# A change to a kernel

A Trainium2 kernel in raw Bass. Each change is traced through the code before it is run; then its result is given, and at the end why.

## The inputs

From the reference program:

~~~python
D_MODEL = 1024
BATCH = 1
SEQ = 512
DEPTH = 2
N_MIXERS = 2
N_GLA_LAYERS = (DEPTH + 1) // 2
N_SGU_LAYERS = DEPTH // 2
GLA_HEADS = 4
GLA_DK = D_MODEL // 2
GLA_DV = D_MODEL
GLA_HK = GLA_DK // GLA_HEADS
GLA_HV = GLA_DV // GLA_HEADS
GLA_GATE_RANK = 16
GLA_TAU = 16.0
GLA_CHUNK = 64
GLA_IN = 2 * GLA_DK + 2 * GLA_DV + GLA_GATE_RANK
SGU_WIDTH = 2 * D_MODEL
SGU_GROUPS = 8
SGU_GC = SGU_WIDTH // SGU_GROUPS
SGU_CHUNK = 128
MOE_GROUPS = 4
MOE_EXPERTS_PER_GROUP = 4
MOE_N_EXPERTS = MOE_GROUPS * MOE_EXPERTS_PER_GROUP
MOE_TOP_K = 2
MOE_FF = D_MODEL // 2
PLE_DIM = 256
NORM_EPS = 1e-6
kernel_name = 'hybrid_gla_sgu_hmoe_ple'
_drawn_inputs = setup_inputs
def setup_inputs(seed: int = 0) -> dict:
    key = jax.random.key(seed)
    ks = jax.random.split(key, 26)
    def nrm(k, shape, scale):
        return jax.random.normal(k, shape, jnp.float32) * scale
    def gain(k, shape):
        return 1.0 + 0.02 * jax.random.normal(k, shape, jnp.float32)
    NA, NB, L, D = N_GLA_LAYERS, N_SGU_LAYERS, DEPTH, D_MODEL
    return {
        'x': nrm(ks[0], (BATCH, SEQ, D), 1.0),
        'p': nrm(ks[1], (DEPTH, BATCH, SEQ, PLE_DIM), 1.0),
        'gla_w_in': nrm(ks[2], (NA, D, GLA_IN), D ** -0.5),
        'gla_w_gate_up': nrm(ks[3], (NA, GLA_GATE_RANK, GLA_DK), GLA_GATE_RANK ** -0.5),
        'gla_b_gate': nrm(ks[4], (NA, GLA_DK), 0.1),
        'gla_g_head': gain(ks[5], (NA, GLA_DV)),
        'gla_w_out': nrm(ks[6], (NA, GLA_DV, D), GLA_DV ** -0.5),
        'sgu_w_in': nrm(ks[7], (NB, D, 2 * SGU_WIDTH), D ** -0.5),
        'sgu_ln_g': gain(ks[8], (NB, SGU_WIDTH)),
        'sgu_ln_b': nrm(ks[9], (NB, SGU_WIDTH), 0.02),
        'sgu_w_s': nrm(ks[10], (NB, SGU_GROUPS, SGU_CHUNK, SGU_CHUNK), 0.5 * SGU_CHUNK ** -0.5),
        'sgu_b_s': gain(ks[11], (NB, SGU_GROUPS, SGU_CHUNK)),
        'sgu_w_out': nrm(ks[12], (NB, SGU_WIDTH, D), SGU_WIDTH ** -0.5),
        'norm_mix_g': gain(ks[13], (L, D)),
        'norm_ffn_g': gain(ks[14], (L, D)),
        'norm_ple_g': gain(ks[15], (L, D)),
        'moe_w_route_group': nrm(ks[16], (L, D, MOE_GROUPS), D ** -0.5),
        'moe_b_route_group': nrm(ks[17], (L, MOE_GROUPS), 0.01),
        'moe_w_route_expert': nrm(ks[18], (L, D, MOE_GROUPS, MOE_EXPERTS_PER_GROUP), D ** -0.5),
        'moe_b_route_expert': nrm(ks[19], (L, MOE_GROUPS, MOE_EXPERTS_PER_GROUP), 0.01),
        'moe_w_gate': nrm(ks[20], (L, MOE_N_EXPERTS, D, MOE_FF), D ** -0.5),
        'moe_w_up': nrm(ks[21], (L, MOE_N_EXPERTS, D, MOE_FF), D ** -0.5),
        'moe_w_down': nrm(ks[22], (L, MOE_N_EXPERTS, MOE_FF, D), MOE_FF ** -0.5),
        'ple_w_up': nrm(ks[23], (L, PLE_DIM, D), PLE_DIM ** -0.5),
        'ple_w_gate': nrm(ks[24], (L, D, D), D ** -0.5),
        'final_norm_g': gain(ks[25], (D,)),
    }
def setup_inputs(seed=0):
    import zlib
    import numpy as np
    out = dict(_drawn_inputs(seed))
    spreads = {}
    factors = {'gla_g_head': 2.861,
     'sgu_ln_g': 47.367,
     'sgu_ln_b': 52.59,
     'sgu_b_s': 20.109,
     'norm_ple_g': 44.892,
     'moe_b_route_group': 27.298,
     'moe_b_route_expert': 15.216,
     'final_norm_g': 7.861,
     'norm_ffn_g': 3.085}
    for name, (base, spread) in spreads.items():
        noise = np.random.default_rng([zlib.crc32(name.encode()), seed]).standard_normal(out[name].shape)
        drawn = base * np.exp(spread * noise) if base else spread * noise
        out[name] = jnp.asarray(drawn.astype(out[name].dtype))
    for name, factor in factors.items():
        out[name] = (out[name] * factor).astype(out[name].dtype)
    return out
~~~

## The kernel

This version passes the check below. Parts that the changes do not touch are left out, as marked.

~~~python
from contextlib import ExitStack
import concourse.bass as bass
from concourse import mybir
F32 = mybir.dt.float32
F32R = mybir.dt.float32r
I32 = mybir.dt.int32
ACT = mybir.ActivationFunctionType
ALU = mybir.AluOpType
AX = mybir.AxisListType
P = 128
D = 1024
SEQ = 512
NT = SEQ // P
KD = D // P
UNIT = 2048
RAW = 3
# ... lines 17 to 19 left out
HV = D // HEADS
CHUNK = 64
TAU = 16.0
EXPERTS = 16
PER_EXPERT = 6
# ... lines 25 to 31 stand in the diff
UP = [16, 141]
MOE = [17, 142]
PG = [113, 238]
SV = [117 + 2 * c for c in range(4)]
# ... lines 36 to 52 stand in the diff
            return (on or stack).enter_context(nc.sbuf_tensor(name, shape, dt))
        def sem(name):
# ... lines 55 to 58 left out
        XTH = sb("XTH", [P, KD, SEQ], F32R)
        XTL = sb("XTL", [P, KD, SEQ], F32R)
        H = sb("H", [P, NT, D])
# ... lines 62 to 71 stand in the diff
        w_tok = sb("w_tok", [P, 2, NT])
        slot_rows = sb("slot_rows", [P, ROUNDS * EXPERTS], I32)
# ... lines 74 to 80 stand in the diff
        before = con[:, C_BEFORE:C_BEFORE + P]
        chunk_mask = con[:, C_CHUNK:C_CHUNK + P]
# ... lines 83 to 90 stand in the diff
            E3 = sb("E3", [P, HEADS, SEQ], on=r1)
            VG = sb("VG", [P, NT, D], on=r1)
            SR = sb("SR", [P, NT, D], on=r1)
# ... lines 94 to 97 left out
        with ExitStack() as r1b:
            sb("skip_E", [P, 3, HEADS * SEQ], on=r1b)
            WAH = sb("WAH", [P, KD, P], F32R, on=r1b)
            WAL = sb("WAL", [P, KD, P], F32R, on=r1b)
            sb("skip_SR", [P, 2 * D], on=r1b)
# ... lines 103 to 109 stand in the diff
            UT = sb("UT", [P, NT, 512], on=r2)
            WST = sb("WST", [P, 8, P], on=r2)
            lnG = sb("lnG", [P, D], on=r2)
            lnB = sb("lnB", [P, D], on=r2)
            vsum = sb("vsum", [P, NT, 4], on=r2)
            vst = sb("vst", [P, 5, NT], on=r2)
        with ExitStack() as r3:
            PU = sb("PU", [P, NT, D], on=r3)
            junk3 = sb("junk3", [P, D], on=r3)
# ... lines 119 to 121 left out
            with ExitStack() as r3e:
                XG = sb("XG", [P, D], on=r3e)
                SG = sb("SG", [P, 512], on=r3e)
                AG = sb("AG", [P, 512], on=r3e)
                ATH = sb("ATH", [P, 4, P], F32R, on=r3e)
                ATL = sb("ATL", [P, 4, P], F32R, on=r3e)
                Y = sb("Y", [P, D], on=r3e)
            Y2 = sb("Y2", [P, 2, 2 * D], on=r3)
            lg = sb("lg", [P, NT, 20], on=r3)
# ... lines 131 to 155 stand in the diff
        hn_stored = [sem(f"hn_stored{b}") for b in range(2)]
# ... lines 157 to 169 left out
        def wait_tile(eng, block, last_unit, j):
            if j < 3:
                eng.wait_ge(S["tile_done"], 3 * dense_order.index(block) + j + 1)
            else:
                eng.wait_ge(S["unit_used"], last_unit + 1)
        def mm3(pe, dst, ah, al, bh, bl, start, stop):
            pe.matmul(dst, ah, bh, start=start, stop=False)
            pe.matmul(dst, ah, bl, start=False, stop=False)
            return pe.matmul(dst, al, bh, start=False, stop=stop)
        block = stack.enter_context(nc.Block())
        @block.sync
# ... lines 181 to 189 stand in the diff
            for u in range(RAW):
                sp.dma_start(raw[:, u, :], weight_stream[u]).then_inc(raw_loaded[u], 16)
            turns = UNITS // RAW
            with sp.Fori(1, turns) as n:
                for s in range(RAW):
                    src = weight_stream[bass.ds(n * RAW + s, 1)].rearrange("u p f -> p (u f)")
                    sp.wait_ge(S["lo_ready"], n * RAW + s - RAW + 1)
                    sp.dma_start(raw[:, s, :], src).then_inc(raw_loaded[s], 16)
# ... lines 198 to 259 left out
        def _(pe):
# ... lines 261 to 274 left out
            def dense(name, u0, base, n_xt, free, feature_major=False):
                for half in range(2):
# ... lines 277 to 281 left out
                    for j in range(4):
# ... lines 283 to 297 left out
                        if j == 3:
                            last.then_inc(S["unit_used"], 1)
# ... lines 300 to 304 left out
                return lambda j: wait_freed(pe, name, j)
# ... lines 306 to 312 stand in the diff
            last.then_inc(S["a_done"], 1)
# ... lines 314 to 343 left out
            for t in range(NT):
# ... lines 345 to 362 left out
                for h in range(HEADS):
                    dst = ps[ob + h // 2][:, (h % 2) * HV:(h % 2 + 1) * HV]
# ... lines 365 to 373 left out
                last.then_inc(S["o_done"], 1)
            transposes(1, 0, lambda t, k: SR[:, t, k * P:(k + 1) * P],
                       lambda t: pe.wait_ge(S["o_gated"], max(t + 1, 3 if t == 1 else 0)))
# ... lines 377 to 389 stand in the diff
                pe.wait_ge(S["lo_ready"], u + 1)
                for c in range(2):
                    for t in range(NT):
# ... lines 393 to 400 left out
                        else:
                            last.then_inc(S["up_done"], 1)
                pe.wait_ge(S["mask16_ready"], layer + 1)
# ... lines 404 to 409 left out
                    last = pe.matmul(ps[7][:, 64:80], ones, M[:, t, :], start=t == 0, stop=t == NT - 1)
# ... lines 411 to 416 stand in the diff
                for half in range(2):
# ... lines 418 to 513 left out
            transposes(4, 0, hn, rows(3))
            dense("sv0", SV[0], 4, 4, after("pg01"))
            dense("sv1", SV[1], 0, 4, xt_free(4))
            dense("sv2", SV[2], 4, 4, after("sv0"))
# ... lines 518 to 524 stand in the diff
                    else:
                        pe.wait_ge(S["prod_done"], 8 * (c - 1) + 2 * t + 2)
# ... lines 527 to 555 left out
        def _(act):
            split = Splitter(act, True)
            steps = [0]
            def link(ins):
                steps[0] += 1
                ins.then_inc(S["act_chain"], 1)
                act.wait_ge(S["act_chain"], steps[0])
# ... lines 563 to 569 left out
            def high(n, base, t):
                for half in range(2):
                    act.wait_ge(S["xt_pe"], 8 * n + 2 * t + half + 1)
                    src = ps[base + 2 * (t % 2) + half][:, :].rearrange("p (k s) -> p k s", k=4)
# ... lines 574 to 582 left out
            def dense_out(name, u0, base, body):
                split.to(u0 + AHEAD)
                split.to(u0 + 1 + AHEAD)
# ... lines 586 to 596 stand in the diff
            act.wait_ge(S["a_done"], 1)
            act.activation(aT[:, :], ps[4][:, :], ACT.Copy).then_inc(S["a_copied"], 1)
            def softplus(h):
                act.wait_ge(S["z_done"], h + 1)
                bias = small[:, S_BG + h:S_BG + h + 1]
# ... lines 602 to 634 left out
            for t in range(NT):
                act.wait_ge(S["o_done"], t + 1)
                if t:
                    act.wait_ge(S["o_gated"], t)
                ob = 2 if t % 2 == 0 else 6
                for h in range(HEADS):
                    src = ps[ob + h // 2][:, (h % 2) * HV:(h % 2 + 1) * HV]
                    link(act.activation(o_junk[:, :], src, ACT.Square, accum_out=oss[:, 0, h:h + 1]))
                act.activation(oss[:, 1, :], oss[:, 0, :], ACT.Sqrt, bias=EPS, scale=1.0 / HV).then_inc(S["o_root"], 1)
            for t in range(NT):
                high(1, 0, t)
            split.to(GO0 + 1 + AHEAD)
            split.to(GO1 + 1 + AHEAD)
            def split_p(layer):
# ... lines 649 to 654 stand in the diff
                def up(c, t):
                    if c == 1 and t == NT - 1:
                        act.wait_ge(S["unit_used"], UP[layer] + 1)
                    else:
                        act.wait_ge(S["up_done"], 7 * layer + 4 * c + t + 1)
# ... lines 660 to 738 left out
            def ple(layer, n, m):
                norm_phase(n, 4, m, lambda t: act.wait_ge(S["combined"], 4 * layer + t + 1), junk3[:, :])
                for c in range(2):
                    def body(j, bank, c=c):
                        if c == 1:
# ... lines 744 to 749 stand in the diff
            moe(0)
            ple(0, 3, 2)
            norm_phase(4, 0, 3, lambda t: act.wait_ge(S["ple_added"], 4 + t + 1), junk3[:, :])
# ... lines 753 to 764 left out
            for c in range(4):
                def gelu_u(j, bank, c=c):
                    if c:
                        act.wait_ge(S["prod_done"], 8 * (c - 1) + 2 * j + 2)
                    return act.activation(UT[:, j, :], bank[:, :], ACT.Gelu_apprx_tanh)
                dense_out(f"su{c}", SU[c], 4, gelu_u)
            for half in range(2):
                for t in range(NT):
                    high(5 + half, 4 if half == 0 else 0, t)
# ... lines 774 to 779 stand in the diff
            moe(1)
            ple(1, 8, 5)
            for t in range(NT):
                stat(6, t, lambda t: act.wait_ge(S["ple_added"], 12 + t + 1), junk3[:, :])
        @block.vector
        def _(dve):
            split = Splitter(dve, False)
            steps = [0]
            def link(ins):
                steps[0] += 1
                ins.then_inc(S["dve_chain"], 1)
                dve.wait_ge(S["dve_chain"], steps[0])
# ... lines 792 to 807 left out
            def low(n, base, t):
                for half in range(2):
                    dve.wait_ge(S["xt_hi"], 8 * n + 2 * t + half + 1)
                    src = ps[base + 2 * (t % 2) + half][:, :].rearrange("p (k s) -> p k s", k=4)
                    at = (slice(None), slice(4 * half, 4 * half + 4), slice(t * P, (t + 1) * P))
# ... lines 813 to 820 left out
            def add_out(name, u0, base, c):
                split.to(u0 + AHEAD)
                split.to(u0 + 1 + AHEAD)
                for j in range(4):
# ... lines 825 to 836 stand in the diff
            for h in range(HEADS):
                bias = small[:, S_BG + h:S_BG + h + 1]
# ... lines 839 to 842 left out
                dve.tensor_tensor(E2[:, h, :], E2[:, h, :], E1[:, h, :], ALU.subtract).then_inc(S["z_read"], 1)
# ... lines 844 to 871 left out
            dve.wait_ge(S["gain_loaded"], 32)
            for t in range(NT):
                wait_freed(dve, "r1", t)
                dve.tensor_tensor(SR[:, t, :], SR[:, t, :], gain[:, :], ALU.mult).then_inc(S["sr_scaled"], 1)
            def mask(t):
                dve.wait_ge(S["score_done"], t + 1)
                if t >= 2:
                    dve.wait_ge(S["o_done"], t - 1)
# ... lines 880 to 885 stand in the diff
                    mask(t + 1)
                for c in range(2):
# ... lines 888 to 890 left out
                    dve.wait_ge(S["kv_done"], n + 1)
                    if n:
                        dve.wait_ge(S["state_ready"], n)
# ... lines 894 to 907 left out
                for h in range(HEADS):
                    at = SR[:, t, h * HV:(h + 1) * HV]
                    last = dve.scalar_tensor_tensor(out=at, in0=ps[ob + h // 2][:, (h % 2) * HV:(h % 2 + 1) * HV],
                                                    scalar=oss[:, 2, h:h + 1], in1=at, op0=ALU.mult, op1=ALU.mult)
                last.then_inc(S["o_gated"], 1)
                dve.wait_ge(S["o_gated"], t + 1)
# ... lines 914 to 919 stand in the diff
                dve.tensor_tensor(pTL[:, :, :], pT[:, :, :], pTH[:, :, :], ALU.subtract).then_inc(S["pt_lo"], 1)
            def route(layer):
                split.to(UP[layer] + AHEAD)
                L4 = [P, NT, 4]
                dve.wait_ge(S["router_done"], layer + 1)
# ... lines 925 to 949 left out
                dve.tensor_tensor(r1t[:, 2, :], r1t[:, 5, :], r1t[:, 4, :], ALU.subtract).then_inc(S["exp_in"], 1)
                link(dve.tensor_tensor(v44(1), chosen, r4[:, 4, :, :].unsqueeze(2).broadcast_to(L16), ALU.mult))
                link(dve.tensor_tensor(v44(3), chosen, r4[:, 6, :, :].unsqueeze(2).broadcast_to(L16), ALU.mult))
                dve.tensor_tensor(r16[:, 2, :, :], r16[:, 1, :, :], r16[:, 3, :, :], ALU.add)\
                    .then_inc(S["mask16_ready"], 1)
                dve.wait_ge(S["exp_out"], 2 * layer + 2)
                link(dve.tensor_reduce(r1t[:, 6, :], r4[:, 1, :, :], AX.X, ALU.add))
                link(dve.tensor_scalar(r1t[:, 7, :], r1t[:, 3, :], 1.0, None, ALU.add))
# ... lines 958 to 982 stand in the diff
                need_flat = need.rearrange("p r e -> p (r e)")
                pick = junk3[:, 0:EXTRA * ROUNDS * EXPERTS].rearrange("p (k n) -> p k n", k=EXTRA)
                entry = junk3[:, 512:512 + EXTRA * ROUNDS * EXPERTS].rearrange("p (k n) -> p k n", k=EXTRA)
                link(dve.memset(need[:, 0, :], 0.0))
                for r in range(1, ROUNDS):
                    link(dve.tensor_scalar(need[:, r, :], ps[7][:, 64:80], float(r * P), None, ALU.is_gt))
                link(dve.tensor_tensor_scan(number, ones[:, 0:ROUNDS * EXPERTS], need_flat, 0.0, ALU.mult, ALU.add))
                link(dve.tensor_tensor(pick, number.unsqueeze(1).broadcast_to(full),
                                       numbers.unsqueeze(2).broadcast_to(full), ALU.is_equal))
                link(dve.tensor_tensor(pick, pick, need_flat.unsqueeze(1).broadcast_to(full), ALU.mult))
                for k in range(3):
                    link(dve.tensor_tensor(entry, pick, tables[:, k, :].unsqueeze(1).broadcast_to(full), ALU.mult))
                    link(dve.tensor_reduce(extra_f[:, 1 + k, 0:EXTRA], entry, AX.X, ALU.add))
                if layer:
                    link(dve.tensor_scalar(extra_f[:, 2:4, 0:EXTRA], extra_f[:, 2:4, 0:EXTRA],
                                           float(MOE[1] - MOE[0]), None, ALU.add))
                link(dve.tensor_copy(extra_i[:, 1:4, 0:EXTRA], extra_f[:, 1:4, 0:EXTRA]))
                dve.tensor_copy(extra_i[:, 0, 0:1], number[:, ROUNDS * EXPERTS - 1:ROUNDS * EXPERTS])\
                    .then_inc(S["extra_ready"], 1)
# ... lines 1002 to 1053 left out
            def ple(layer, n, m, gain_no):
                combine(layer)
                norm_phase(n, 4, m, gain_no)
                for c in range(2):
                    split.to(PG[layer] + 2 * c + AHEAD)
                    split.to(PG[layer] + 2 * c + 1 + AHEAD)
                    for j in range(4):
                        wait_freed(dve, f"pg{layer}{c}", j)
                        at = slice(c * 512, (c + 1) * 512)
# ... lines 1063 to 1076 left out
            for t in range(NT):
                wait_freed(dve, "sv3", t)
# ... lines 1079 to 1095 stand in the diff
                for t in range(NT):
                    wait_freed(dve, f"su{c}", t)
                    dve.wait_ge(S["s_done"], 4 * c + t + 1)
                    for gg in range(2):
                        g = 2 * c + gg
                        dve.scalar_tensor_tensor(
# ... lines 1102 to 1110 stand in the diff
            split_p(1)
            route(1)
            moe(1)
# ... lines 1114 to 1117 left out
        def _(pool):
            copies = [0]
            def load_gain(k, ready):
                ready()
                pool.dma_start(gain[:, :], gains_in[k]).then_inc(S["gain_loaded"], 16)
# ... lines 1123 to 1142 stand in the diff
                if not first:
# ... lines 1144 to 1147 left out
                pool.indirect_dma_start(out=XG[:, :], out_offset=None, in_=hn_dram[layer],
                                        in_offset=bass.IndirectOffsetOnAxis(ap=gather_col[:, :], axis=0),
                                        bounds_check=SEQ - 1, oob_is_err=False).then_inc(S["gathered"], 16)
            def scatter(layer, e):
# ... lines 1152 to 1157 left out
                pool.indirect_dma_start(out=y_dram[layer], out_offset=bass.IndirectOffsetOnAxis(ap=scatter_col[:, :], axis=0),
                                        in_=Y[:, :], in_offset=None,
                                        bounds_check=2 * SEQ - 1, oob_is_err=False).then_inc(S["scattered"], 16)
            def col(table, c, to):
                copies[0] += 1
# ... lines 1163 to 1183 stand in the diff
                for i in range(2, EXPERTS + 2):
# ... lines 1185 to 1189 left out
                pool.wait_ge(S["extra_ready"], layer + 1)
                count = pool.value_load(extra_i[0:1, 0, 0:1], min_val=0, max_val=EXTRA)
                for n in range(EXTRA):
                    with pool.If(count > n):
# ... lines 1194 to 1196 left out
                        pool.indirect_dma_start(
                            out=XG[:, :], out_offset=None, in_=hn_dram[layer],
                            in_offset=bass.IndirectOffsetOnAxis(ap=gather_col[:, :], axis=0),
                            bounds_check=SEQ - 1, oob_is_err=False).then_inc(v["gathered"], 16)
# ... lines 1201 to 1203 left out
                        pool.indirect_dma_start(
                            out=y_dram[layer],
                            out_offset=bass.IndirectOffsetOnAxis(ap=scatter_col[:, :], axis=0),
                            in_=Y[:, :], in_offset=None,
                            bounds_check=2 * SEQ - 1, oob_is_err=False).then_inc(v["scattered"], 16)
# ... lines 1209 to 1220 left out
            pool.dma_start(WST[:, :, :], ws_in).then_inc(S["ws_loaded"], 16)
            for half in range(2):
                if half:
                    pool.wait_ge(S["ln_done"], NT)
                pool.dma_start(lnG[:, :], ln_in[2 * half]).then_inc(S["ln_loaded"], 16)
# ... lines 1226 to 1231 stand in the diff
            load_gain(6, after_rows(4))
            moe(1, 4)
            load_gain(7, after_rows(5))
def _lay_out(a):
    import numpy as np
    f = {k: np.asarray(v) for k, v in a.items()}
    stream = np.empty((UNITS, P, UNIT), np.float32)
    at = [0]
    def put(w):
        stream[at[0]] = w.reshape(4, P, 512).transpose(1, 0, 2).reshape(P, UNIT)
        at[0] += 1
    def block(w, c):
        for half in range(w.shape[0] // 512):
            put(w[half * 512:(half + 1) * 512, c:c + 512])
    def moe(layer):
        stream[at[0]] = f["ple_w_up"][layer].reshape(2, P, D).transpose(1, 0, 2).reshape(P, UNIT)
# ... lines 1248 to 1268 left out
    for half in range(2):
# ... lines 1270 to 1275 left out
    con = np.zeros((P, C_END), np.float32)
# ... lines 1277 to 1281 left out
    con[:, C_CAUSAL:C_CAUSAL + P] = i <= j
    con[:, C_TIE:C_TIE + 16] = np.tile([4, 3, 2, 1], NT)
    con[:, C_EOFF:C_EOFF + 64] = np.tile(np.arange(16), NT)
    con[:, C_NUM:C_NUM + EXTRA] = np.arange(1, EXTRA + 1)
# ... lines 1286 to 1308 stand in the diff
    wgu[0:16] = f["gla_w_gate_up"][0]
    gains = np.stack([rep(v) for v in (
        f["norm_mix_g"][0], f["gla_g_head"][0], f["norm_ffn_g"][0], f["norm_ple_g"][0],
        f["norm_mix_g"][1], f["norm_ffn_g"][1], f["norm_ple_g"][1], f["final_norm_g"])])
    ln = np.stack([rep(v) for half in range(2) for v in (
        f["sgu_ln_g"][0][half * D:(half + 1) * D], f["sgu_ln_b"][0][half * D:(half + 1) * D])])
# ... lines 1315 to 1321 stand in the diff
    import concourse.bacc as _bacc
# ... lines 1323 to 1325 left out
    args = [nc.dram_tensor(k, v.shape, mybir.dt.from_np(v.dtype), kind="ExternalInput").ap()
            for k, v in arrays.items()]
# ... lines 1328 to 1337 stand in the diff
~~~

## The check

Each version is built for the chip and then run in the instruction-level simulator with its race detector on. The run must end, and the outputs must be finite and agree with the reference within bounds. A version can fail by a data race, a semaphore race, a deadlock, NaN or inf, wrong values, a read of memory that it has not written, or a refusal by the build. The simulator fills memory that was never written with NaN and refuses most reads of bytes that still belong to an earlier tile.

## Change 1, to the kernel above

~~~diff
--- before.py
+++ after.py
@@ -25,7 +25,6 @@
 EPS = 1e-6
 BIG = 1 << 20
 ROUNDS = SEQ // P
-SLOTS = P * ROUNDS * EXPERTS
 EXTRA = 2 * SEQ // P - 1
 FAR = -3.0e38
 V0, Q, K, V1, R0, R1, GO0, GO1 = range(0, 16, 2)
@@ -36,17 +35,19 @@
 SU = [125 + 2 * c for c in range(4)]
 SO = [[133, 135], [137, 139]]
 UNITS = 242
-MISC = 16 * 7
+MISC = 16 * 5
 C_ID, C_ONE, C_BEFORE, C_CHUNK, C_CAUSAL, C_TIE, C_EOFF = 0, 128, 256, 384, 512, 640, 656
 C_NUM = C_EOFF + 64
 C_TAB = C_NUM + EXTRA + 1
-C_END = C_TAB + 3 * ROUNDS * EXPERTS
+C_IOTA = C_TAB + 3 * ROUNDS * EXPERTS
+C_ROW = C_IOTA + P
+C_END = C_ROW + 2 * NT
 S_BG, S_BS, S_RB = 0, 4, 12
 S_END = 12 + 160
 def unit_of(layer, i, j):
     return MOE[layer] + (j if isinstance(i, int) and i == 0 else PER_EXPERT * i - 2 + j)
-def build(nc, weight_stream, x_in, consts_in, ids_in, scan_in, small_in, gains_in, ln_in, router_in, wa_in, wgu_in, ws_in,
-          pt_in, out, hn_dram, y_dram, list_dram):
+def build(nc, weight_stream, x_in, consts_in, scan_in, small_in, gains_in, ln_in, router_in, wa_in, wgu_in, ws_in,
+          pt_in, out, hn_dram, y_dram):
     stack = ExitStack()
     with stack:
         def sb(name, shape, dt=F32, on=None):
@@ -62,10 +63,7 @@
         HN = sb("HN", [P, 2, D])
         gain = sb("gain", [P, D])
         con = sb("con", [P, C_END])
-        ids = sb("ids", [P, 2 * NT], I32)
         small = sb("small", [P, S_END])
-        RWH = sb("RWH", [P, 2, KD, 20], F32R)
-        RWL = sb("RWL", [P, 2, KD, 20], F32R)
         square_sum = sb("square_sum", [P, NT])
         root = sb("root", [P, NT])
         rstd = sb("rstd", [P, NT])
@@ -74,7 +72,6 @@
         slot_tokens = sb("slot_tokens", [P, ROUNDS * EXPERTS], I32)
         gather_col = sb("gather_col", [P, 1], I32)
         scatter_col = sb("scatter_col", [P, 1], I32)
-        empty = sb("empty", [P, ROUNDS * EXPERTS], I32)
         extra_i = sb("extra_i", [P, 4, EXTRA + 1], I32)
         ident = con[:, C_ID:C_ID + P]
         ones = con[:, C_ONE:C_ONE + P]
@@ -83,8 +80,10 @@
         causal = con[:, C_CAUSAL:C_CAUSAL + P]
         tie = con[:, C_TIE:C_TIE + 16].rearrange("p (t e) -> p t e", t=NT)
         eoff = con[:, C_EOFF:C_EOFF + 64].rearrange("p (t e) -> p t e", t=NT)
+        iota = con[:, C_IOTA:C_IOTA + P]
+        row_number = con[:, C_ROW:C_ROW + 2 * NT]
         numbers = con[:, C_NUM:C_NUM + EXTRA]
-        tables = con[:, C_TAB:C_END].rearrange("p (k n) -> p k n", k=3)
+        tables = con[:, C_TAB:C_IOTA].rearrange("p (k n) -> p k n", k=3)
         with ExitStack() as r1:
             E1 = sb("E1", [P, HEADS, SEQ], on=r1)
             E2 = sb("E2", [P, HEADS, SEQ], on=r1)
@@ -103,7 +102,6 @@
             WGU = sb("WGU", [P, 4 * P], on=r1b)
             aT = sb("aT", [P, SEQ], on=r1b)
             rwa = sb("rwa", [P, KD, P], on=r1b)
-            rwr = sb("rwr", [P, 2, KD, 20], on=r1b)
             scan_mask = sb("scan_mask", [P, SEQ], on=r1b)
         with ExitStack() as r2:
             VS = sb("VS", [P, NT, 2 * D], on=r2)
@@ -131,25 +129,32 @@
             r4 = sb("r4", [P, 12, NT, 4], on=r3)
             r16 = sb("r16", [P, 6, NT, 16], on=r3)
             r1t = sb("r1t", [P, 12, NT], on=r3)
-            pos_f = sb("pos_f", [P, 2, NT], on=r3)
-            pos_i = sb("pos_i", [P, 2 * NT], I32, on=r3)
+            place = sb("place", [P, 5, 2, NT], on=r3)
             extra_f = sb("extra_f", [P, 4, EXTRA + 1], on=r3)
+        with ExitStack() as r3w:
+            sb("skip_PU_p", [P, 2, NT * D], on=r3w)
+            RWH = sb("RWH", [P, KD, P], F32R, on=r3w)
+            rw = sb("rw", [P, KD, P], on=r3w)
+            sb("skip_AT", [P, 2 * 512], on=r3w)
+            RWL = sb("RWL", [P, KD, P], F32R, on=r3w)
         XO = HN[:, 0, :].rearrange("p (k s) -> p k s", k=KD)
         AO = HN[:, 1, 0:512].rearrange("p (k s) -> p k s", k=4)
         with ExitStack() as r3o:
             sb("skip_PU", [P, NT * D], on=r3o)
             WOV = sb("WOV", [P, 2, UNIT], on=r3o)
+        slot_marks = junk3[:, :].rearrange("p (a n) -> p a n", a=2 * NT)
+        column_rows = AG[:, :].rearrange("p (a n) -> p a n", a=2 * NT)
         GT = Y2[:, 0:1, :].rearrange("p a (j n) -> p (a j) n", j=NT)
         AS = bcum[:, :, :].rearrange("p b (h i) -> p b h i", h=HEADS)
         ST = HN[:, :, :].rearrange("p b (h v) -> p b h v", h=HEADS)
         ps = [stack.enter_context(nc.psum_tensor(f"bank{i}", [P, 512], F32)) for i in range(8)]
         raw_loaded = [sem(f"raw_loaded{i}") for i in range(RAW)]
         S = {n: sem(n) for n in (
-            "hi_ready lo_ready unit_used x_loaded misc_loaded gain_loaded ln_loaded pt_loaded list_cleared "
+            "hi_ready lo_ready unit_used x_loaded misc_loaded gain_loaded ln_loaded pt_loaded rw_loaded rw_hi rw_lo "
             "rows_ready rms_ready xt_pe xt_hi xt_lo tile_done freed_act freed_dve early_split_hi early_split_lo "
             "a_done a_copied z_done z_read abs_read decay_act bc_ready dlt_ready e_ready kt_done kt_copied sr_scaled "
-            "score_done mask_done kv_done state_ready o_done o_root o_gated act_chain dve_chain pool_chain up_done "
-            "router_done exp_in exp_out mask16_ready rank_done routed slots_written extra_ready slots_loaded slots_ready "
+            "score_done mask_done kv_done state_ready o_done o_root o_gated act_chain dve_chain up_done "
+            "router_done exp_in exp_out logits_formed logits_copied xg_cleared mask16_ready rank_done marks_ready slots_formed extra_ready slots_ready "
             "pt_hi pt_lo at_pe at_hi at_lo gx_pe gx_hi gx_lo silu_ready glu_ready y_act y_dve gathered scattered "
             "col_copied combined ple_added ln_root ln_done mean_ready s_done prod_done ws_loaded ws_masked "
             "out_ready out_stored").split()}
@@ -181,9 +186,7 @@
         def _(sp):
             sp.dma_start(H[:, :, :], x_in).then_inc(S["x_loaded"], 16)
             sp.dma_start(con[:, :], consts_in).then_inc(S["misc_loaded"], 16)
-            sp.dma_start(ids[:, :], ids_in).then_inc(S["misc_loaded"], 16)
             sp.dma_start(small[:, :], small_in).then_inc(S["misc_loaded"], 16)
-            sp.dma_start(rwr[:, :, :, :], router_in).then_inc(S["misc_loaded"], 16)
             sp.dma_start(rwa[:, :, :], wa_in).then_inc(S["misc_loaded"], 16)
             sp.dma_start(scan_mask[:, :], scan_in).then_inc(S["misc_loaded"], 16)
             sp.dma_start(WGU[:, :], wgu_in).then_inc(S["misc_loaded"], 16)
@@ -306,7 +309,7 @@
             pe.wait_ge(S["misc_loaded"], MISC)
             transposes(0, 0, hn, rows(0))
             pe.wait_ge(S["xt_lo"], 8)
-            pe.wait_ge(S["early_split_lo"], 2)
+            pe.wait_ge(S["early_split_lo"], 1)
             for k in range(KD):
                 last = mm3(pe, ps[4][:, :], WAH[:, k, :], WAL[:, k, :], XTH[:, k, :], XTL[:, k, :],
                            k == 0, k == KD - 1)
@@ -377,13 +380,15 @@
             dense("go0", GO0, 4, 1, lambda j: None)
             dense("go1", GO1, 0, 1, xt_free(1))
             def router(layer, n_xt):
-                pe.wait_ge(S["early_split_lo"], 2)
+                pe.wait_ge(S["rw_lo"], layer + 1)
                 pe.wait_ge(S["xt_lo"], 8 * n_xt + 8)
-                for t in range(NT):
-                    for k in range(KD):
-                        last = mm3(pe, ps[6][:, t * 20:(t + 1) * 20], XTH[:, k, t * P:(t + 1) * P],
-                                   XTL[:, k, t * P:(t + 1) * P], RWH[:, layer, k, :], RWL[:, layer, k, :],
-                                   k == 0, k == KD - 1)
+                for k in range(KD):
+                    last = mm3(pe, ps[4][:, :], RWH[:, k, :], RWL[:, k, :], XTH[:, k, :], XTL[:, k, :],
+                               k == 0, k == KD - 1)
+                last.then_inc(S["logits_formed"], 1)
+                pe.wait_ge(S["logits_copied"], layer + 1)
+                for t in range(NT):
+                    last = pe.transpose(ps[6][:, t * 20:(t + 1) * 20], SG[0:20, t * P:(t + 1) * P], ident[0:20, 0:20])
                 last.then_inc(S["router_done"], 1)
                 u = UP[layer]
                 pe.wait_ge(S["pt_lo"], layer + 1)
@@ -411,6 +416,11 @@
                 last.then_inc(S["rank_done"], 1)
                 for t in range(NT):
                     wait_freed(pe, f"up{layer}1", t)
+                pe.wait_ge(S["marks_ready"], layer + 1)
+                for kt in range(2 * NT):
+                    last = pe.matmul(ps[6][:, 128:192], slot_marks[:, kt, :], column_rows[:, kt, :],
+                                     start=kt == 0, stop=kt == 2 * NT - 1)
+                last.then_inc(S["slots_formed"], 1)
             def gather_transposes(layer, e):
                 q = EXPERTS * layer + e
                 pe.wait_ge(S["gathered"], 16 * q + 16)
@@ -518,7 +528,7 @@
             dense("sv3", SV[3], 0, 4, after("sv1"))
             for c in range(4):
                 dense(f"su{c}", SU[c], 4, 4, after("sv2" if c == 0 else f"su{c - 1}"))
-                pe.wait_ge(S["ln_done"], 2 * NT)
+                pe.wait_ge(S["ln_done"], NT if c < 2 else 2 * NT)
                 for t in range(NT):
                     if c == 0:
                         wait_freed(pe, "sv3", t)
@@ -586,11 +596,8 @@
                 for j in range(4):
                     wait_tile(act, name, u0 + 1, j)
                     body(j, ps[base + j]).then_inc(S["freed_act"], 1)
-            def early(src, dst, k):
-                act.activation(dst, src, ACT.Copy).then_inc(S["early_split_hi"], 1)
             act.wait_ge(S["misc_loaded"], MISC)
-            early(rwa[:, :, :], WAH[:, :, :], 0)
-            early(rwr[:, :, :, :], RWH[:, :, :, :], 1)
+            act.activation(WAH[:, :, :], rwa[:, :, :], ACT.Copy).then_inc(S["early_split_hi"], 1)
             split.to(1)
             junk1 = E1[:, 0:2, :].rearrange("p a s -> p (a s)")
             norm_phase(0, 0, 0, lambda t: act.wait_ge(S["x_loaded"], 16), junk1)
@@ -649,6 +656,8 @@
                 act.wait_ge(S["pt_loaded"], 16 * layer + 16)
                 act.activation(pTH[:, :, :], pT[:, :, :], ACT.Copy).then_inc(S["pt_hi"], 1)
             def route(layer):
+                act.wait_ge(S["logits_formed"], layer + 1)
+                act.activation(SG[0:20, :], ps[4][0:20, :], ACT.Copy).then_inc(S["logits_copied"], 1)
                 split.to(UP[layer] + AHEAD)
                 act.wait_ge(S["exp_in"], 2 * layer + 1)
                 act.activation(r4[:, 1, :, :], r4[:, 0, :, :], ACT.Exp).then_inc(S["exp_out"], 1)
@@ -744,6 +753,10 @@
                             act.wait_ge(S["ple_added"], 8 * layer + j + 1)
                         return act.activation(GT[:, j, :], bank[:, :], ACT.Sigmoid)
                     dense_out(f"pg{layer}{c}", PG[layer] + 2 * c, 4 * c, body)
+            def split_router(layer):
+                act.wait_ge(S["rw_loaded"], 16 * layer + 16)
+                act.activation(RWH[:, :, :], rw[:, :, :], ACT.Copy).then_inc(S["rw_hi"], 1)
+            split_router(0)
             norm_phase(2, 4, 1, lambda t: wait_freed(act, "go1", t), junk3[:, :])
             split_p(0)
             route(0)
@@ -774,6 +787,7 @@
                 for c in range(2):
                     split.to(SO[half][c] + AHEAD)
                     split.to(SO[half][c] + 1 + AHEAD)
+            split_router(1)
             norm_phase(7, 4, 4, lambda t: wait_freed(act, "so11", t), junk3[:, :])
             split_p(1)
             route(1)
@@ -825,12 +839,8 @@
                     wait_tile(dve, name, u0 + 1, j)
                     at = H[:, j, c * 512:(c + 1) * 512]
                     dve.tensor_tensor(at, ps[base + j][:, :], at, ALU.add).then_inc(S["freed_dve"], 1)
-            dve.memset(empty[:, :], BIG).then_inc(S["pool_chain"], 1)
-            for k, (low_part, full, high_part) in enumerate((
-                    (WAL[:, :, :], rwa[:, :, :], WAH[:, :, :]),
-                    (RWL[:, :, :, :], rwr[:, :, :, :], RWH[:, :, :, :]))):
-                dve.wait_ge(S["early_split_hi"], k + 1)
-                dve.tensor_tensor(low_part, full, high_part, ALU.subtract).then_inc(S["early_split_lo"], 1)
+            dve.wait_ge(S["early_split_hi"], 1)
+            dve.tensor_tensor(WAL[:, :, :], rwa[:, :, :], WAH[:, :, :], ALU.subtract).then_inc(S["early_split_lo"], 1)
             split.to(1)
             norm_phase(0, 0, 0, 0)
             split.to(V0 + 1 + AHEAD)
@@ -880,6 +890,9 @@
                 dve.tensor_tensor(AS[:, t % 2, :, :], ps[t % 2][:, :].rearrange("p (h i) -> p h i", h=HEADS),
                                   chunk_mask.unsqueeze(1).broadcast_to([P, HEADS, P]), ALU.mult)\
                     .then_inc(S["mask_done"], 1)
+            def split_router(layer):
+                dve.wait_ge(S["rw_hi"], layer + 1)
+                dve.tensor_tensor(RWL[:, :, :], rw[:, :, :], RWH[:, :, :], ALU.subtract).then_inc(S["rw_lo"], 1)
             mask(0)
             for t in range(NT):
                 if t + 1 < NT:
@@ -914,6 +927,7 @@
             for t in range(NT):
                 low(1, 0, t)
             add_out("go0", GO0, 4, 0)
+            split_router(0)
             add_out("go1", GO1, 0, 1)
             def split_p(layer):
                 dve.wait_ge(S["pt_hi"], layer + 1)
@@ -958,25 +972,39 @@
                 link(dve.tensor_tensor(r1t[:, 8, :], r1t[:, 6, :], r1t[:, 7, :], ALU.mult))
                 link(dve.reciprocal(w_tok[:, 0, :], r1t[:, 8, :]))
                 link(dve.tensor_tensor(w_tok[:, 1, :], w_tok[:, 0, :], r1t[:, 3, :], ALU.mult))
+                for k, mask_k in enumerate((1, 3)):
+                    link(dve.tensor_tensor(r16[:, 5, :, :], r16[:, mask_k, :, :], eoff, ALU.mult))
+                    link(dve.tensor_reduce(place[:, 1, k, :], r16[:, 5, :, :], AX.X, ALU.add))
                 dve.wait_ge(S["rank_done"], layer + 1)
-                rank = ps[7][:, 0:64].rearrange("p (t e) -> p t e", t=NT)
-                link(dve.tensor_scalar(r16[:, 4, :, :], rank, float(P), None, ALU.is_ge))
+                rank_all = ps[7][:, 0:64].rearrange("p (t e) -> p t e", t=NT)
+                for k, mask_k in enumerate((1, 3)):
+                    link(dve.tensor_tensor(r16[:, 4 + k, :, :], r16[:, mask_k, :, :], rank_all, ALU.mult))
+                link(dve.tensor_reduce(place[:, 0, :, :], r16[:, 4:6, :, :], AX.X, ALU.add))
+                rank, expert, rnd, slot, column = (place[:, k, :, :] for k in range(5))
+                link(dve.tensor_scalar(rnd, rank, float(P), None, ALU.is_ge))
                 for k in range(2, ROUNDS):
-                    link(dve.scalar_tensor_tensor(out=r16[:, 4, :, :], in0=rank, scalar=float(k * P),
-                                                  in1=r16[:, 4, :, :], op0=ALU.is_ge, op1=ALU.add))
-                link(dve.scalar_tensor_tensor(out=r16[:, 5, :, :], in0=rank, scalar=float(ROUNDS * EXPERTS), in1=eoff,
+                    link(dve.scalar_tensor_tensor(out=rnd, in0=rank, scalar=float(k * P), in1=rnd,
+                                                  op0=ALU.is_ge, op1=ALU.add))
+                link(dve.scalar_tensor_tensor(out=slot, in0=rnd, scalar=float(-P), in1=rank,
                                               op0=ALU.mult, op1=ALU.add))
-                link(dve.scalar_tensor_tensor(out=r16[:, 5, :, :], in0=r16[:, 4, :, :],
-                                              scalar=float(EXPERTS - P * ROUNDS * EXPERTS), in1=r16[:, 5, :, :],
+                link(dve.scalar_tensor_tensor(out=column, in0=rnd, scalar=float(EXPERTS), in1=expert,
                                               op0=ALU.mult, op1=ALU.add))
-                for k, which in enumerate((1, 3)):
-                    link(dve.tensor_tensor(r16[:, which, :, :], r16[:, which, :, :], r16[:, 5, :, :], ALU.mult))
-                    link(dve.tensor_reduce(pos_f[:, k, :], r16[:, which, :, :], AX.X, ALU.add))
-                dve.tensor_copy(pos_i[:, :], pos_f[:, :, :].rearrange("p k t -> p (k t)")).then_inc(S["routed"], 1)
-                list_extra(layer)
-                dve.wait_ge(S["slots_loaded"], 16 * layer + 16)
+                flat = lambda v: v.rearrange("p k t -> p (k t)")
+                marks, columns = [P, 2 * NT, P], [P, 2 * NT, ROUNDS * EXPERTS]
+                link(dve.tensor_tensor(slot_marks, iota.unsqueeze(1).broadcast_to(marks),
+                                       flat(slot).unsqueeze(2).broadcast_to(marks), ALU.is_equal))
+                link(dve.tensor_tensor(column_rows, iota[:, 0:ROUNDS * EXPERTS].unsqueeze(1).broadcast_to(columns),
+                                       flat(column).unsqueeze(2).broadcast_to(columns), ALU.is_equal))
+                dve.tensor_tensor(column_rows, column_rows, row_number.unsqueeze(2).broadcast_to(columns), ALU.mult)\
+                    .then_inc(S["marks_ready"], 1)
+                dve.wait_ge(S["slots_formed"], layer + 1)
+                table, far = ps[6][:, 128:192], r16[:, 4, :, :].rearrange("p t e -> p (t e)")
+                link(dve.tensor_scalar(far, table, 0.0, float(BIG), ALU.is_equal, ALU.mult))
+                link(dve.scalar_tensor_tensor(out=far, in0=table, scalar=-1.0, in1=far, op0=ALU.add, op1=ALU.add))
+                link(dve.tensor_copy(slot_rows[:, :], far))
                 dve.tensor_scalar(slot_tokens[:, :], slot_rows[:, :], 1, None, ALU.logical_shift_right)\
                     .then_inc(S["slots_ready"], 1)
+                list_extra(layer)
             def list_extra(layer):
                 full = [P, EXTRA, ROUNDS * EXPERTS]
                 need, number = r16[:, 0, :, :], r16[:, 1, :, :].rearrange("p r e -> p (r e)")
@@ -1079,17 +1107,18 @@
                 link(dve.tensor_reduce(vst[:, 0, t:t + 1], vsum[:, t, :], AX.X, ALU.add))
                 dve.tensor_scalar(vst[:, 1, t:t + 1], vst[:, 0, t:t + 1], -1.0 / (2 * D), None, ALU.mult)\
                     .then_inc(S["mean_ready"], 1)
-            for t in range(NT):
-                dve.wait_ge(S["ln_root"], t + 1)
-                link(dve.reciprocal(vst[:, 4, t:t + 1], vst[:, 3, t:t + 1]))
-                link(dve.tensor_scalar(VS[:, t, :], VS[:, t, :], vst[:, 1, t:t + 1], vst[:, 4, t:t + 1],
-                                       ALU.add, ALU.mult))
-            for half in range(2):
-                dve.wait_ge(S["ln_loaded"], 32 * half + 32)
+            def layer_norm(half):
                 for t in range(NT):
                     at = VS[:, t, half * D:(half + 1) * D]
+                    if half == 0:
+                        dve.wait_ge(S["ln_root"], t + 1)
+                        link(dve.reciprocal(vst[:, 4, t:t + 1], vst[:, 3, t:t + 1]))
+                    link(dve.tensor_scalar(at, at, vst[:, 1, t:t + 1], vst[:, 4, t:t + 1], ALU.add, ALU.mult))
+                    if t == 0:
+                        dve.wait_ge(S["ln_loaded"], 32 * half + 32)
                     link(dve.tensor_tensor(at, at, lnG[:, :], ALU.mult))
                     dve.tensor_tensor(at, at, lnB[:, :], ALU.add).then_inc(S["ln_done"], 1)
+            layer_norm(0)
             for c in range(4):
                 split.to(SU[c] + AHEAD)
                 split.to(SU[c] + 1 + AHEAD)
@@ -1102,9 +1131,13 @@
                             out=VS[:, t, g * 256:(g + 1) * 256], in0=ps[t][:, gg * 256:(gg + 1) * 256],
                             scalar=small[:, S_BS + g:S_BS + g + 1], in1=UT[:, t, gg * 256:(gg + 1) * 256],
                             op0=ALU.add, op1=ALU.mult).then_inc(S["prod_done"], 1)
+                if c == 0:
+                    layer_norm(1)
             for half in range(2):
                 for t in range(NT):
                     low(5 + half, 4 if half == 0 else 0, t)
+                if half == 1:
+                    split_router(1)
                 for c in range(2):
                     add_out(f"so{half}{c}", SO[half][c], 4 * ((half + c) % 2), c)
             norm_phase(7, 4, 4, 5, store=1)
@@ -1123,20 +1156,18 @@
             def after_rows(m):
                 return lambda: pool.wait_ge(S["rows_ready"], 4 * m + 4)
             load_gain(0, lambda: None)
-            pool.wait_ge(S["pool_chain"], 1)
-            for layer in range(2):
-                pool.dma_start(list_dram[layer].rearrange("(p f) o -> p (f o)", p=P), empty[:, :])\
-                    .then_inc(S["list_cleared"], 16)
             load_gain(1, after_rows(0))
             load_gain(2, lambda: pool.wait_ge(S["sr_scaled"], NT))
             pool.wait_ge(S["o_gated"], NT)
             pool.dma_start(pT[:, :, :], pt_in[0]).then_inc(S["pt_loaded"], 16)
+            pool.wait_ge(S["xt_pe"], 16)
+            pool.dma_start(rw[:, :, :], router_in[0]).then_inc(S["rw_loaded"], 16)
             def store_rows(layer, m):
                 for t in range(NT):
                     pool.wait_ge(S["rows_ready"], 4 * m + t + 1)
                     pool.dma_start(hn_dram[layer][t * P:(t + 1) * P, :], HN[:, t % 2, :]).then_inc(hn_stored[t % 2], 16)
-                    if t == 0:
-                        pool.memset(XG[:, :], 0.0).then_inc(S["pool_chain"], 1)
+                pool.wait_ge(S["router_done"], layer + 1)
+                pool.memset(XG[:, :], 0.0).then_inc(S["xg_cleared"], 1)
             def gather(layer, e):
                 q = EXPERTS * layer + e
                 first = isinstance(e, int) and e == 0
@@ -1163,21 +1194,9 @@
                 pool.tensor_copy(to[:, :], table[:, c:c + 1]).then_inc(S["col_copied"], 1)
                 pool.wait_ge(S["col_copied"], copies[0])
             def moe(layer, m):
-                pool.wait_ge(S["routed"], layer + 1)
-                pool.wait_ge(S["list_cleared"], 32)
-                for k in range(2):
-                    for t in range(NT):
-                        pool.indirect_dma_start(
-                            out=list_dram[layer],
-                            out_offset=bass.IndirectOffsetOnAxis(ap=pos_i[:, k * NT + t:k * NT + t + 1], axis=0),
-                            in_=ids[:, 2 * t + k:2 * t + k + 1], in_offset=None,
-                            bounds_check=SLOTS - 1, oob_is_err=False).then_inc(S["slots_written"], 16)
-                pool.wait_ge(S["slots_written"], 16 * 8 * (layer + 1))
-                pool.dma_start(slot_rows[:, :], list_dram[layer].rearrange("(p f) o -> p (f o)", p=P))\
-                    .then_inc(S["slots_loaded"], 16)
                 for b in range(2):
                     pool.wait_ge(hn_stored[b], 32 * layer + 32)
-                pool.wait_ge(S["pool_chain"], layer + 2)
+                pool.wait_ge(S["xg_cleared"], layer + 1)
                 pool.wait_ge(S["slots_ready"], layer + 1)
                 for e in range(4):
                     gather(layer, e)
@@ -1226,6 +1245,8 @@
                 pool.dma_start(lnB[:, :], ln_in[2 * half + 1]).then_inc(S["ln_loaded"], 16)
                 if half == 0:
                     load_gain(5, after_rows(3))
+            pool.wait_ge(S["prod_done"], 32)
+            pool.dma_start(rw[:, :, :], router_in[1]).then_inc(S["rw_loaded"], 16)
             pool.wait_ge(S["xt_pe"], 8 * 7)
             pool.dma_start(pT[:, :, :], pt_in[1]).then_inc(S["pt_loaded"], 16)
             store_rows(1, 4)
@@ -1286,23 +1307,23 @@
     pairs, e = np.arange(ROUNDS * EXPERTS), np.arange(ROUNDS * EXPERTS) % EXPERTS
     gate = [unit_of(0, int(k), 0) for k in e]
     down = [unit_of(0, int(k) + 1, 0 if k == EXPERTS - 1 else 4) for k in e]
-    con[:, C_TAB:C_END] = np.concatenate([pairs, gate, down])
+    con[:, C_TAB:C_IOTA] = np.concatenate([pairs, gate, down])
+    con[:, C_IOTA:C_IOTA + P] = np.arange(P)
     scan = np.tile((np.arange(SEQ) % CHUNK != 0).astype(np.float32), (P, 1))
-    ids = np.zeros((P, 2 * NT), np.int32)
     for t in range(NT):
         for k in range(2):
-            ids[:, 2 * t + k] = 2 * (t * P + np.arange(P)) + k
+            con[:, C_ROW + k * NT + t] = 2 * (t * P + np.arange(P)) + k + 1
     small = np.zeros((P, S_END), np.float32)
     small[:, S_BG:S_BG + 4] = f["gla_b_gate"][0].reshape(4, P).T
     small[:, S_BS:S_BS + 8] = f["sgu_b_s"][0].T
-    router = np.empty((P, 2, KD, 20), np.float32)
+    router = np.zeros((2, P, KD, P), np.float32)
     for layer in range(2):
         for t in range(NT):
             c = S_RB + 80 * layer + 20 * t
             small[:, c:c + 4] = f["moe_b_route_group"][layer]
             small[:, c + 4:c + 20] = f["moe_b_route_expert"][layer].reshape(16)
-        router[:, layer, :, 0:4] = f["moe_w_route_group"][layer].reshape(KD, P, 4).transpose(1, 0, 2)
-        router[:, layer, :, 4:20] = f["moe_w_route_expert"][layer].reshape(KD, P, 16).transpose(1, 0, 2)
+        router[layer, :, :, 0:4] = f["moe_w_route_group"][layer].reshape(KD, P, 4).transpose(1, 0, 2)
+        router[layer, :, :, 4:20] = f["moe_w_route_expert"][layer].reshape(KD, P, 16).transpose(1, 0, 2)
     wa = np.zeros((P, KD, P), np.float32)
     wa[:, :, 0:16] = f["gla_w_in"][0][:, 3072:3088].reshape(KD, P, 16).transpose(1, 0, 2)
     wgu = np.zeros((P, 512), np.float32)
@@ -1315,7 +1336,7 @@
     ws = f["sgu_w_s"][0].transpose(2, 0, 1)
     pt = np.stack([f["p"][i, 0].T.reshape(2, P, SEQ).transpose(1, 0, 2) for i in range(2)])
     x = f["x"][0].reshape(NT, P, D).transpose(1, 0, 2)
-    return {"weight_stream": stream, "x": x, "constants": con, "ids": ids, "scan": scan, "small": small,
+    return {"weight_stream": stream, "x": x, "constants": con, "scan": scan, "small": small,
             "gains": gains, "ln": ln, "router": router, "wa": wa, "wgu": wgu, "ws": ws, "pt": pt}
 def kernel(**inputs):
     import numpy as _np
@@ -1328,10 +1349,9 @@
     out = nc.dram_tensor("out", (NT, P, D), F32, kind="ExternalOutput").ap()
     hn = [nc.dram_tensor(f"hn{i}", (SEQ, D), F32).ap() for i in range(2)]
     y = [nc.dram_tensor(f"y{i}", (2 * SEQ, D), F32).ap() for i in range(2)]
-    slots = [nc.dram_tensor(f"slots{i}", (SLOTS, 1), I32).ap() for i in range(2)]
     ins = dict(zip(arrays, args))
-    build(nc, ins["in_weight_stream"], ins["in_x"], ins["in_constants"], ins["in_ids"], ins["in_scan"],
+    build(nc, ins["in_weight_stream"], ins["in_x"], ins["in_constants"], ins["in_scan"],
           ins["in_small"], ins["in_gains"], ins["in_ln"], ins["in_router"], ins["in_wa"], ins["in_wgu"],
-          ins["in_ws"], ins["in_pt"], out, hn, y, slots)
+          ins["in_ws"], ins["in_pt"], out, hn, y)
     r = _run(nc, [arrays], core_ids=[0])
     return r.results[0]["out"].reshape(1, SEQ, D)
~~~

### Trace

1. The hunks in order.
 - Constants: `SLOTS` goes, `MISC` becomes 16*5, `C_IOTA` and `C_ROW` extend `con`.
 - SBUF: `ids`, `empty`, resident `RWH`/`RWL` and `rwr` go. `place` replaces `pos_f`/`pos_i`. Overlay `r3w` holds `RWH`, `rw`, `RWL`. `slot_marks` aliases `junk3`; `column_rows` aliases `AG`.
 - Semaphores: `rw_*`, `logits_*`, `xg_cleared`, `marks_ready`, `slots_formed` are new; `pool_chain`, `routed`, `list_cleared`, `slots_written`, `slots_loaded` go.
 - PE: router logits go feature-major into `ps[4]`, are copied to `SG`, and are transposed into `ps[6]`. The slot table is a matmul into `ps[6][:, 128:192]`.
 - ACT and DVE: router split per layer, logits copy, new slot arithmetic, `list_extra` moved to the end, `layer_norm` by halves.
 - Pool: loads of `rw`, later `XG` clear, scatter of ids removed. Host tables follow.

2. Loads. Remaining increments of `misc_loaded` are con, small, rwa, scan_mask, WGU: 5 × 16 = 80 = `MISC`. `early_split_lo` now reaches 1 and PE waits for 1. `WAL` is still produced from `rwa` after `early_split_hi` 1. This closes.

3. Names. `pool_chain` was incremented by DVE and Pool; the printed users are all removed. `list_dram` leaves both signature and call: nc, weight_stream, x, consts, scan, small, gains, ln, router, wa, wgu, ws, pt, out, hn, y match the 16 parameters. The host return drops `ids`. `C_TAB:C_IOTA` is 192 columns, as before.

4. The overlay. PU is NT*D*4 = 16 KiB per partition, junk3 4 KiB. The lines between junk3 and r3e are left out; the name "skip_PU_p" with [P, 2, NT*D] suggests 32 KiB, PU plus junk3 and pT, pTH, pTL: pT is [P, 2, SEQ] = 4 KiB, so junk3+pT+pTH+pTL = 16 KiB, total 32 KiB. `RWH` is KD*P*4 = 4 KiB and lies on XG, `rw` takes the next 4 KiB, SG and AG (2+2 KiB). The skip of 2*512*4 = 4 KiB is ATH and ATL (2+2). `RWL` is 4 KiB, on Y. The sizes fit r3e exactly.

5. Does the r3w overlay, hence SG, clash with the logits copy? `SG` covers the first half of `rw`. Readers of `rw` are the ACT split (earlier on ACT, `rw_hi`) and the DVE subtraction (`rw_lo`). ACT writes SG after `logits_formed`, which PE issues after waiting `rw_lo` ≥ layer+1. That orders both reads before the write. Padded rows of `router` are zero, so `ps[4]` is finite; only 20 rows are copied. This closes.

6. `AG` as `column_rows`: 8 × 64 × 4 = 2048 bytes, equal to AG. DVE writes it after `rank_done`, behind its own `rw_lo` read, and that read completed before PE's router. `slot_marks` is 8 × 128 = 1024 floats, equal to junk3. junk3 is ACT's Square scratch in norm_phase(2, 4, 1); `router_done` needs `xt_lo`, which follows the rows and thus ACT's statistics. The DVE waits `router_done`. This closes.

7. `XG` clear: RWH sits on XG. Pool now waits `router_done` ≥ layer+1, so RWH reads by PE are finished. `RWL` lies on Y, first written after gathers. For layer 0, Pool then goes into moe, with `xg_cleared` ≥ 1 before gather. In layer 1 two memsets give 2. This closes.

8. Time of `rw` load, layer 0: the area beneath is r1's or r1b's. r1 is E1 8K, E2 8K, E3 8K, VG 16K, SR 16K, then unseen lines. The r3 bytes at 32–36 KiB fall in VG (24–40 KiB); `rw` at 36–40 KiB is VG; the skip at 40–44 and RWL at 44–48 fall in SR (40–56 KiB). Pool waits `o_gated` NT and `xt_pe` 16; VG's reads end with o matmuls, before `o_gated`. RWH at VG is written by ACT after `rw_loaded`. RWL lies on SR: DVE's split_router(0) comes after `low(1,…)` and go0, and SR's transposes end at `xt_pe` 16. `pT` at 20 KiB falls in E3 as before.

9. Do ACT and DVE deadlock around split_router(0)? ACT waits `rw_loaded` 16 after `split.to(GO1+1+AHEAD)`. Pool has `load_gain(2)`, `o_gated`, pT load, `xt_pe` 16: none waits on ACT's later work. DVE waits `rw_hi` after go0; ACT's split does not need DVE's `add_out("go1", ...)`. Both proceed.

10. Layer 1, `rw` load: r2 overlays: VS is 32 KiB, UT 8 KiB (32–40), WST 4 KiB (40–44), lnG 4 KiB (44–48), lnB 48–52. RWH and rw lie on UT; RWL on lnG. Pool waits `prod_done` 32: UT's last reads. Its DMA into rw is then ordered. ACT's split_router(1) writes RWH after `rw_loaded` 32, so UT is dead. DVE's RWL overwrites lnG, last read by DVE in layer_norm(1), each followed by `link`. WST ends at 44 KiB and is untouched. In DVE order the split sits at half 1 after low(6); ACT's split_router(1) comes after its output loop with only `split.to` calls. Does ACT's weight splitting there need DVE? It goes to SO[1][1]+1+AHEAD, which requires unit use by PE of so units. Those could wait on `freed_dve` of add_out, since banks alternate.

11. Test that. SO[1] = [137, 139], so ACT must reach unit 140+AHEAD before split_router(1). DVE waits `rw_hi` ≥ 2 before add_out("so10") and before splitting 137+AHEAD upward. Does ACT's high half of unit 137+AHEAD and beyond depend on DVE? Each hi/lo buffer slot is reusable only once PE has used the earlier unit, and PE use needs `lo_ready`, which DVE increments. DVE has reached SO[0][1]+1+AHEAD = 136+AHEAD, so `lo_ready` stops at 137+AHEAD. PE can use units through 136+AHEAD in splits, but tile banks matter: so10 uses base 4, so11 base 0. dense so10 may run if banks 4–7 are free; so11 needs banks 0–3, freed by so01 (base 4*((0+1)%2)=4) and so10 (base 4*((1+0)%2)=4), so11 base 0.

12. Bases exactly: so00 0, so01 4, so10 4, so11 0. so11 does not reuse so10's banks. PE processes 137 to 140 given `lo_ready` through 136+AHEAD. ACT must produce high for 140+AHEAD, requiring the slot of an earlier unit. With hi ring depth R, unit 140+AHEAD needs unit 140+AHEAD−R used. AHEAD and R are in left-out lines. Also the raw buffer has RAW = 3 slots: raw of unit u is loaded only once `lo_ready` ≥ u−3+1. Unit 140+AHEAD therefore needs `lo_ready` ≥ 138+AHEAD, printed as `sp.wait_ge(S["lo_ready"], n * RAW + s - RAW + 1)`.

13. DVE's count: its last low before the block is the one reached by `split.to(SO[0][1] + 1 + AHEAD)`. By ACT's twin `split.to(1)` before unit 0 and 1 are needed, target u either includes u or excludes it. Inclusive, units 0..136+AHEAD give `lo_ready` = 137+AHEAD, one below 138+AHEAD; exclusive, both sides shift by one and the gap of four units is unchanged. ACT's targets are 4 beyond DVE's, while raw allows only 3. Does ACT's so loop cover half 1 before split_router(1)? The printed context is `for c in range(2): split.to(SO[half][c] + AHEAD); split.to(SO[half][c] + 1 + AHEAD)` inside `for half`, and split_router(1) follows at outer indentation. So ACT needs raw of unit 140+AHEAD (137, 138, 139, 140 are four units), which needs DVE's low of 137+AHEAD. DVE issues that only in `for c` after split_router(1), which waits `rw_hi` 2, given by ACT after the loop. SP waits DVE, DVE waits ACT, ACT waits SP: a cycle.

14. Escapes tested: a clamp of split.to at UNITS = 242 is far above 140. Splits elsewhere on DVE between SO[0][1] and the block: the low loop of half 1 is `for t: low(5 + half, ...)`, whose printed lines show no split. On layer 0 the same question: ACT's `split.to(GO1 + 1 + AHEAD)` is 15+AHEAD before split_router(0); DVE is after add_out go0, at 13+AHEAD: two units ahead, within three. That one closes, so the half-1 gap of four is the difference.

15. Slot arithmetic in brief: table = row+1 sums, 0 becomes BIG−1 and is out of bounds; `ps[6][:, 128:192]` is a fresh group in a bank whose logits occupy 0–80 and are already read. float32 holds the values exactly, PE fp32 operands too. It holds for the printed lines. `layer_norm(1)` runs after c == 0, while PE at c = 1 needs `ln_done` NT only; Pool's second lnG load waits NT. No fault there.

16. Weighing: the rest closes; the riskiest place is the second split_router. The raw ring of three against a gap of four stops ACT, DVE and SP on every schedule. The unseen Splitter body could only soften this if ACT's step did not need the loaded raw unit. The forecast is a hang before layer 1's router.

Verdict before the run: it deadlocks (chance of passing: 17 in 100).

### Result

The version deadlocked.

~~~text
DeadlockException: Deadlock detected!
simulate(): machine quiescent with 17 timeline(s) still parked — deadlock:
  core 0 I-3674: parked on SemWait { wait: SyncWait { sync_type: semaphore, id: 104, ant_name: Some("lo_ready"), wait_mode: sem_ge_imm, wait_value: Some(140), wait_reg: None }, receive_overhead_ns: 12 }
  core 0 I-5869: parked on SemWait { wait: SyncWait { sync_type: semaphore, id: 101, ant_name: Some("raw_loaded1"), wait_mode: sem_ge_imm, wait_value: Some(768), wait_reg: None }, receive_overhead_ns: 4 }
  core 0 I-7407: parked on SemWait { wait: SyncWait { sync_type: semaphore, id: 112, ant_name: Some("rw_hi"), wait_mode: sem_ge_imm, wait_value: Some(2), wait_reg: None }, receive_overhead_ns: 7 }
[cut]
~~~

## Trying a fix

Step 13 found it: the message, cut after three lines, shows `rw_hi` 2, `raw_loaded1` 768 (unit 142, load 48 of slot 1) and `lo_ready` 140, which that load needs. DVE must finish both `add_out` calls before waiting for `rw_hi`; its splits then match ACT's.

~~~diff
--- before.py
+++ after.py
@@ -1137,8 +1137,7 @@
                 for t in range(NT):
                     low(5 + half, 4 if half == 0 else 0, t)
-                if half == 1:
-                    split_router(1)
                 for c in range(2):
                     add_out(f"so{half}{c}", SO[half][c], 4 * ((half + c) % 2), c)
+            split_router(1)
             norm_phase(7, 4, 4, 5, store=1)
             split_p(1)
~~~

DVE lowers the same four units that ACT splits before `split_router(1)`, so the gap is gone. PE asks for `rw_lo` 2 only in the second router, and `RWL` still lands on the dead `lnG`. The remaining risk is a hidden second fault: `list_extra` now reads `ps[7][:, 64:80]` after `slots_ready`, when PE may already fill banks for the gather. The banks are not printed, so a pass is likely but not certain. Chance of passing: 77 in 100.

The patched version passed the check.

The pass confirms that moving DVE's wait behind the splits breaks the cycle; no chip ran the patched version. It cures the fault; the `RWL` subtraction now comes after the adds of `so10` and `so11`. "DVE must finish both `add_out` calls" is too strong: after `add_out("so10", ...)` DVE has reached 138+AHEAD, two units behind ACT's 140+AHEAD. The later `list_extra` passed too, though its bank timing rests on left-out lines.

## Why change 1 failed

The rule is `sp.wait_ge(S["lo_ready"], n * RAW + s - RAW + 1)`: highs may lead lows by three units at most. Before the change both router splits stood in the early block, so no `rw_hi` wait cut through the SO splits. The Trainium skill's page on debugging hangs lists unsatisfiable semaphore waits as a cause, so a chip would hang too (not run).

The trace in hindsight. The forecast was right, and step 13 decided it. Step 11 is false in "so11 needs banks 0–3, freed by so01": so01 has base 4, and the base-0 block before so11 is so00; step 12 partly repairs this. Step 12 is false in "PE processes 137 to 140": `lo_ready` stopped at 139, and unit 139 needs 140, so PE stops after 138. Step 14's layer 0 margin held, since DVE got past its wait for `rw_hi` ≥ 1 and parked on the one for 2. The first result settles the doubt about the unseen `Splitter`: ACT does park on raw. The patched version's pass shows that no other fault lay behind the cycle for this check. Steps 4 and 8 rested partly on left-out sizes, step 12 on the left-out ring depth.

To carry over. When a cross-engine wait is placed between split targets that share a raw ring, compare the last target that the signalling engine must reach before its signal with the last one that the waiting engine reaches before its wait. Where the waiting engine is the one that frees the raw slots, the signalling engine's excess must not exceed the ring's slots, here three.
